# A change to a kernel

A Trainium2 kernel in Tile for eight cores. Each change is traced through the code before it is run; then its result is given, and at the end why.

## The inputs

From the reference program:

~~~python
D_MODEL = 1024
BATCH = 1
SEQ = 1024
DEPTH = 1
HEAD_DIM = 64
ATTN_HEADS = 8
ATTN_WIDTH = ATTN_HEADS * HEAD_DIM
ROPE_DIM = HEAD_DIM // 4
ROPE_THETA = 500000.0
DILATED_PATTERNS = ((128, 1), (512, 4), (2048, 16))
HG_HEADS = 4
HG_EXPAND = 128
HG_VDIM = 128
HG_KDIM = HG_HEADS * HG_EXPAND
HG_WIDTH = HG_HEADS * HG_VDIM
HG_CHUNK = 64
MIX_WIDTH = ATTN_WIDTH + HG_WIDTH
IN_SIZES = (ATTN_WIDTH, ATTN_WIDTH, ATTN_WIDTH, HG_KDIM, HG_KDIM, HG_WIDTH, HG_WIDTH)
IN_COLS = sum(IN_SIZES)
D_FF = 2816
EPS = 1e-6
NEG_INF = -1e30
kernel_name = 'hymba_longnet_hgrn2_macaron_block'
_drawn_inputs = setup_float32
def setup_float32(seed: int = 0) -> dict:
    key = jax.random.key(0)
    ks = jax.random.split(key, 20)
    f32 = jnp.float32
    def nrm(k, shape, fan_in):
        return jax.random.normal(k, shape, f32) * (fan_in ** -0.5)
    def gain(k, shape):
        return 1.0 + 0.02 * jax.random.normal(k, shape, f32)
    return {
        'x': jax.random.normal(ks[0], (BATCH, SEQ, D_MODEL), f32),
        'ffn1_norm': gain(ks[1], (DEPTH, D_MODEL)),
        'ffn1_w1': nrm(ks[2], (DEPTH, D_MODEL, D_FF), D_MODEL),
        'ffn1_w3': nrm(ks[3], (DEPTH, D_MODEL, D_FF), D_MODEL),
        'ffn1_w2': nrm(ks[4], (DEPTH, D_FF, D_MODEL), D_FF),
        'mix_norm': gain(ks[5], (DEPTH, D_MODEL)),
        'w_in': nrm(ks[6], (DEPTH, D_MODEL, IN_COLS), D_MODEL),
        'q_norm': gain(ks[7], (DEPTH, HEAD_DIM)),
        'k_norm': gain(ks[8], (DEPTH, HEAD_DIM)),
        'hg_lb_logits': 0.1 * jax.random.normal(ks[9], (DEPTH + 1, HG_KDIM), f32),
        'hg_out_norm': gain(ks[10], (DEPTH, HG_VDIM)),
        'w_out': nrm(ks[11], (DEPTH, MIX_WIDTH, D_MODEL), MIX_WIDTH),
        'ffn2_norm': gain(ks[12], (DEPTH, D_MODEL)),
        'ffn2_w1': nrm(ks[13], (DEPTH, D_MODEL, D_FF), D_MODEL),
        'ffn2_w3': nrm(ks[14], (DEPTH, D_MODEL, D_FF), D_MODEL),
        'ffn2_w2': nrm(ks[15], (DEPTH, D_FF, D_MODEL), D_FF),
    }
def setup_float32(seed=0):
    import zlib
    import numpy as np
    out = dict(_drawn_inputs(seed))
    spreads = {}
    factors = {'ffn1_norm': 5.018,
     'mix_norm': 3.17,
     'q_norm': 8.0,
     'k_norm': 8.0,
     'hg_out_norm': 6.46,
     'ffn2_norm': 7.812}
    for name, (base, spread) in spreads.items():
        noise = np.random.default_rng([zlib.crc32(name.encode()), seed]).standard_normal(out[name].shape)
        drawn = base * np.exp(spread * noise) if base else spread * noise
        out[name] = __import__('jax').numpy.asarray(drawn.astype(out[name].dtype))
    for name, factor in factors.items():
        out[name] = (out[name] * factor).astype(out[name].dtype)
    return out
def setup_inputs():
    return {k: jnp.asarray(v).astype(jnp.bfloat16) for k, v in setup_float32(0).items()}
~~~

## The kernel

This version passes the check below.

~~~python
import math
import ml_dtypes
import numpy as np
import concourse.bass as bass
import concourse.tile as tile
from concourse import mybir
from concourse.libnrt import PhysicalAddress, get_dma_mask_from_physical
from concourse.replica_groups import logical_to_physical_core_id
BF = mybir.dt.bfloat16
F32 = mybir.dt.float32
ALU = mybir.AluOpType
ACTF = mybir.ActivationFunctionType
GROUP = [list(range(8))]
EPS = 1e-6
S = 1024
D = 1024
FL = 1408
NJ = FL // 128
def input_shard_spec():
    return {
        "ffn1_w1": (None, None, "hbm"),
        "ffn1_w3": (None, None, "hbm"),
        "ffn1_w2": (None, "hbm", None),
        "ffn2_w1": (None, None, "hbm"),
        "ffn2_w3": (None, None, "hbm"),
        "ffn2_w2": (None, "hbm", None),
    }
def _constants():
    bf = ml_dtypes.bfloat16
    c = {}
    blk = np.kron(np.eye(2), np.ones((64, 64)))
    rot = np.zeros((128, 128), np.float32)
    for b in (0, 64):
        for i in range(8):
            rot[b + i + 8, b + i] = -1.0
            rot[b + i, b + i + 8] = 1.0
    s_, t_ = np.meshgrid(np.arange(128), np.arange(128), indexing="ij")
    mask = (s_ // 64 == t_ // 64) & (s_ <= t_)
    c["pack"] = np.concatenate([blk, rot, mask], axis=1).astype(bf)
    inv = np.float32(500000.0) ** (-np.arange(0, 16, 2, dtype=np.float32) / np.float32(16))
    ang = np.arange(S, dtype=np.float32)[None, :] * inv[:, None].astype(np.float32)
    c["rope"] = np.concatenate([np.concatenate([f(ang)] * 2) for f in (np.cos, np.sin)], axis=1).astype(np.float32)
    d = np.arange(128)[:, None] - (np.arange(S)[None, :] - 896)
    cnt = (
        ((d >= 0) & (d <= 128)).astype(np.float64)
        + ((d >= 0) & (d <= 512) & (d % 4 == 0))
        + ((d >= 0) & (d % 16 == 0))
    )
    c["logc"] = np.where(cnt > 0, np.log(np.maximum(cnt, 1)), -1e30).astype(bf)
    return c
def kernel(tc, ins, outs):
    nc = tc.nc
    out = outs[0]
    con = {k: nc.inline_tensor(v, name="c_" + k) for k, v in _constants().items()}
    with tc.sbuf_pool(name="sb", bufs=1) as sb, tc.sbuf_pool(name="wk", bufs=1) as wk, \
            tc.psum_pool(name="ps", bufs=1) as pp:
        with tc.manual_schedule(engines={mybir.EngineType.SP, mybir.EngineType.Pool}):
            _body(tc, nc, ins, out, con, sb, wk, pp)
def _body(tc, nc, ins, out, con, sb, wk, pp):
    mm, act, dve, pool = nc.tensor.matmul, nc.scalar.activation, nc.vector, nc.gpsimd
    cnt = [0]
    def nm(s):
        cnt[0] += 1
        return f"{s}{cnt[0]}"
    BANKS = {"bk": 3, "n": 1, "mx": 4}
    def psum(shape, tag, dt=F32):
        return pp.tile(shape, dt, name=nm(tag), tag=tag, bufs=BANKS[tag])
    def tmp(shape, dt, tag, bufs=1):
        return wk.tile(shape, dt, name=nm(tag), tag=tag, bufs=bufs)
    w_in = ins["w_in"]
    pid = nc.sync.partition_id()
    par = (pid // 2) * 2 + 1 - pid % 2
    head = pid // 2
    recvY = [sb.tile([128, 512], BF, name=f"recvY{c}") for c in range(2)]
    hA = [wk.tile([128, 8, 512], BF, name=f"hA{c}", tag=f"hA{c}", bufs=1) for c in range(2)]
    mr = [sb.tile([128, 8, 64], BF, name=f"mr{c}") for c in range(2)]
    h2 = [sb.tile([128, 2, 8, 64], BF, name=f"h2{c}") for c in range(2)]
    recvZ = [sb.tile([128, 512], BF, name=f"recvZ{c}") for c in range(2)]
    oT = [sb.tile([128, 8, 256], BF, name=f"oT{h}") for h in range(2)]
    PIECES = (((0, 512), (512, 512)), ((0, 256), (256, 256), (512, 256), (768, 256)))
    oAll = [nc.dram_tensor(f"oAll{o}", [8, 64, w], BF) for o, w in PIECES[0]]
    shared = [t[:] for t in recvY + hA + mr] + [t[:, 1] for t in h2] + [t[:] for t in recvZ]
    shared += [o[:, :, :] for o in oAll] + [t[:] for t in oT]
    nwr = sb.tile([32, 128], BF, name="nwr")
    ident = sb.tile([128, 128], BF, name="ident")
    pack = sb.tile([128, 3, 128], BF, name="pack")
    blk, rotT, mask = (pack[:, i] for i in range(3))
    rope = sb.tile([128, 2, S], F32, name="rope")
    cos, sin = rope[:, 0], rope[:, 1]
    logc = sb.tile([128, S], BF, name="logc")
    onesb = sb.tile([128, 128], BF, name="onesb")
    ones = sb.tile([128, 128], BF, name="ones")
    eps = sb.tile([128, 1], F32, name="eps")
    one1 = sb.tile([128, 1], F32, name="one1")
    nwa = sb.tile([8, 128], BF, name="nwa")
    nc.scalar.dma_start(out=nwa[:], in_=ins["ffn1_norm"][0].rearrange("(k p) -> k p", p=128))
    xo = tmp([128, 2, D], BF, "k4", 2)
    x3 = ins["x"][0].rearrange("(c r) d -> c r d", c=2)
    apid = nc.scalar.partition_id()
    apar = (apid // 2) * 2 + 1 - apid % 2
    nc.sync.dma_start(out=xo[:, 0], in_=x3[:, bass.ds(pid * 64, 64), :])
    nc.scalar.dma_start(out=xo[:, 1], in_=x3[:, bass.ds(apar * 64, 64), :])
    nc.scalar.preload_act_table_set("natural_log_exp_and_others")
    pool.memset(ident[:], 0.0)
    pool.affine_select(out=ident[:], in_=ident[:], compare_op=ALU.not_equal, fill=1.0, base=0,
                       pattern=[[-1, 128]], channel_multiplier=1)
    dve.memset(nwr[:], 0.0)
    dve.memset(ones[:], 1.0)
    dve.memset(onesb[:], 1.0)
    dve.memset(onesb[0:64], 0.0)
    dve.memset(eps[:], EPS)
    dve.memset(one1[:], 1.0)
    ahead = apid // 2
    nc.scalar.dma_start(out=nwr[25:27, :], in_=ins["hg_lb_logits"][:, bass.ds(ahead * 128, 128)])
    for i, n in ((1, "mix_norm"), (2, "ffn2_norm")):
        pool.dma_start(out=nwr[i * 8:(i + 1) * 8, :], in_=ins[n][0].rearrange("(k p) -> k p", p=128))
    pool.dma_start(out=nwr[24:25, 0:64], in_=ins["q_norm"][0:1, :])
    pool.dma_start(out=nwr[24:25, 64:128], in_=ins["k_norm"][0:1, :])
    pool.dma_start(out=nwr[27:28, :], in_=ins["hg_out_norm"][0:1, :])
    pool.dma_start(out=nwr[28:29, 0:64], in_=ins["hg_out_norm"][0:1, 64:128])
    pool.dma_start(out=nwr[28:29, 64:128], in_=ins["hg_out_norm"][0:1, 0:64])
    qT = sb.tile([128, S], BF, name="qT")
    kT = sb.tile([128, S], BF, name="kT")
    va = sb.tile([128, 8, 64], BF, name="va")
    ibd = sb.tile([128, 8, 2, 64], BF, name="ibd")
    itk = sb.tile([128, 8, 64], BF, name="itk")
    stf = [sb.tile([128, 9, 64], F32, name="stf0")] * 2
    pool.memset(ibd[:], 0.0)
    pool.memset(stf[0][:, 0], 0.0)
    pool.memset(rope[:, 0], 1.0)
    pool.memset(rope[:, 1], 0.0)
    ident2 = sb.tile([128, 128], BF, name="ident2")
    CB = ((0, 256), (256, 384), (640, 384), (1024, 384))
    FW = {1: {}, 2: {}}
    def load_up(n, bi):
        o, w = CB[bi]
        for nmw in ("w1", "w3"):
            t = wk.tile([128, 8, w], BF, name=nm(nmw), tag=f"{nmw}b{bi}", bufs=1)
            nc.sync.dma_start(
                out=t[:], in_=ins[f"ffn{n}_{nmw}"][0, :, o:o + w].rearrange("(k p) f -> p k f", p=128))
            for jj in range(w // 128):
                FW[n][nmw, o // 128 + jj] = t[:, :, jj * 128:(jj + 1) * 128]
    def load_down(n):
        w2 = wk.tile([128, NJ, D], BF, name=nm("w2"), tag="w2", bufs=1)
        for d0 in (0, 512):
            nc.sync.dma_start(
                out=w2[:, :, d0:d0 + 512],
                in_=ins[f"ffn{n}_w2"][0, :, d0:d0 + 512].rearrange("(j p) d -> p j d", p=128))
        FW[n]["w2"] = w2
    for bi in range(4):
        load_up(1, bi)
    load_down(1)
    def col_slice(t, lo, base, n):
        nc.sync.dma_start(out=t[:, :, lo:lo + n],
                          in_=w_in[0, :, bass.ds(base, n)].rearrange("(k p) f -> p k f", p=128))
    wqk = sb.tile([128, 8, 128], BF, name="wqk")
    whf = sb.tile([128, 8, 128], BF, name="whf")
    whq = sb.tile([128, 8, 128], BF, name="whq")
    wvi = sb.tile([128, 8, 128], BF, name="wvi")
    tick = sb.tile([1, 8], BF, name="tick")
    col_slice(wqk, 0, pid * 64, 64)
    col_slice(wqk, 64, pid * 64 + 512, 64)
    col_slice(whf, 0, head * 128 + 2048, 128)
    col_slice(whq, 0, head * 128 + 1536, 128)
    col_slice(wvi, 0, pid * 64 + 1024, 64)
    col_slice(wvi, 64, pid * 64 + 2560, 64)
    def after(i, ap):
        nc.sync.dma_start(out=tick[:, i:i + 1], in_=ap)
    nw = sb.tile([128, 32], F32, name="nw")
    na = sb.tile([128, 8], F32, name="na")
    xT = sb.tile([128, 8, 128], BF, name="xT")
    xw = tmp([128, 8, 256], BF, "k4", 2)
    sq1 = tmp([128, 8, 256], BF, "hx")
    nap = psum([128, 8], "n", BF)
    nc.tensor.transpose(nap[:], nwa[:], ident[0:8, 0:8])
    dve.tensor_copy(na[:], nap[:])
    for g in range(4):
        tp = psum([128, 2, 256], "bk", BF)
        for kk in range(2):
            for o in range(2):
                k = g * 2 + kk
                nc.tensor.transpose(tp[:, kk, o * 128:(o + 1) * 128], xo[:, o, k * 128:(k + 1) * 128], ident[:])
        for kk in range(2):
            k = g * 2 + kk
            dve.tensor_scalar(xw[:, k], tp[:, kk], na[:, k:k + 1], None, ALU.mult)
        act(sq1[:, g * 2:g * 2 + 2], tp[:], ACTF.Square)
        act(xT[:, g * 2:g * 2 + 2], tp[:, :, 0:128], ACTF.Copy)
    def rstd_from(ss, shape, n, rtag="nf"):
        r = tmp(shape, F32, rtag, 7 if rtag == "f512" else 3)
        act(r[:], ss, ACTF.Ln, scale=1.0 / n, bias=eps[0:shape[0]])
        act(r[:], r[:], ACTF.Exp, scale=-0.5)
        return r
    ssp = psum([128, 256], "n")
    for k in range(8):
        mm(ssp[:], ones[:], sq1[:, k], start=(k == 0), stop=(k == 7))
    hx = tmp([128, 8, 256], BF, "hx")
    r1 = rstd_from(ssp[:], [128, 256], D)
    for g in range(4):
        gs = slice(g * 2, g * 2 + 2)
        dve.tensor_tensor(hx[:, gs], xw[:, gs], r1[:].unsqueeze(1).to_broadcast([128, 2, 256]), ALU.mult)
    def sw1(h1, shape):
        xc = tmp(shape, F32, "sg", 4)
        e = tmp(shape, F32, "sg", 4)
        dve.tensor_scalar(xc[:], h1, -40.0, None, ALU.max)
        act(e[:], xc[:], ACTF.Exp, scale=-1.0)
        act(e[:], e[:], ACTF.Ln, bias=one1[:])
        act(e[:], e[:], ACTF.Exp, scale=-1.0)
        return xc, e
    def sw2(xc, e, h3, dst):
        dve.tensor_tensor(xc[:], xc[:], e[:], ALU.mult)
        dve.tensor_tensor(dst, xc[:], h3, ALU.mult)
    def swiglu(h1, h3, dst, shape):
        xc, e = sw1(h1, shape)
        sw2(xc, e, h3, dst)
    with tc.collective(replica_groups=GROUP, shared_outs=shared, sems=24) as cc:
        sems = list(cc.sems)
        def pair_send(dst, src):
            s_ = sems.pop()
            n = 0
            for arm in tc.SwitchCoreId([mybir.EngineType.Pool], n=128):
                pa = PhysicalAddress.from_phys(logical_to_physical_core_id(arm.logical ^ 1, arm.node_id_4))
                m = get_dma_mask_from_physical(arm.pa.phys, pa.phys)
                n = max(n, bin(m).count("1"))
                cc.remote_dma(dst, src, remote_sem=s_, pid=pa.pnc, routing_id=pa.rid, dma_engine_mask=m)
            cc.wait_inc(s_, n, acquire=[dst])
        def bcast(dst, src, repeat=None, rearrange=None):
            s_ = sems.pop()
            kw = {"repeat": repeat} if repeat else {"rearrange": rearrange}
            inc = cc.remote_dma_broadcast_einops(dst, src, remote_sem=s_, **kw)
            cc.wait_inc(s_, inc, acquire=[dst])
        a1 = tmp([128, NJ, 256], BF, "a")
        a1v = a1[:].rearrange("p j (o c t) -> p j c o t", o=2, c=2)
        xTv = xT[:].rearrange("p k (c t) -> p c k t", c=2)
        hxv = hx[:].rearrange("p k (o c t) -> p k c o t", o=2, c=2)
        def up1(j):
            src = xw if j < 2 else hx
            ph = psum([128, 2, 256], "mx" if j % 2 else "bk")
            for i, w in enumerate(("w1", "w3")):
                for k in range(8):
                    mm(ph[:, i], FW[1][w, j][:, k], src[:, k], start=(k == 0), stop=(k == 7))
            if j < 2:
                hr = tmp([128, 2, 256], F32, "nf", 3)
                dve.tensor_tensor(hr[:], ph[:], r1[:].unsqueeze(1).to_broadcast([128, 2, 256]), ALU.mult)
                ph = hr
            swiglu(ph[:, 0], ph[:, 1], a1[:, j], [128, 256])
        def up_mm(n, j0, j1, rhs, tag):
            ph = psum([128, j1 - j0, 2, 2, 64], tag)
            for jj in range(j1 - j0):
                for i, w in enumerate(("w1", "w3")):
                    for k in range(8):
                        mm(ph[:, jj, i], FW[n][w, j0 + jj][:, k], rhs(k), start=(k == 0), stop=(k == 7))
            return ph
        def up_chunk(n, j0, j1, rhs, dst, tag="bk"):
            nj = j1 - j0
            ph = up_mm(n, j0, j1, rhs, tag)
            swiglu(ph[:, :, 0], ph[:, :, 1], dst, [128, nj, 2, 64])
        for j in range(2):
            up1(j)
        nwp = psum([128, 32], "n", BF)
        nc.tensor.transpose(nwp[:], nwr[:], ident[0:32, 0:32])
        dve.tensor_copy(nw[:], nwp[:])
        qkw = sb.tile([128, 1], F32, name="qkw")
        dve.tensor_scalar(qkw[0:64], nw[0:64, 24:25], 0.125, None, ALU.mult)
        dve.tensor_copy(qkw[64:128], nw[64:128, 24:25])
        lbd = sb.tile([128, 4], F32, name="lbd")
        dve.tensor_tensor(lbd[:, 0:1], nw[:, 26:27], nw[:, 25:26], ALU.subtract)
        dve.tensor_scalar(lbd[:, 0:1], lbd[:, 0:1], 40.0, -40.0, ALU.min, ALU.max)
        act(lbd[:, 1:2], lbd[:, 0:1], ACTF.Exp, scale=-1.0)
        act(lbd[:, 1:2], lbd[:, 1:2], ACTF.Ln, bias=one1[:])
        dve.tensor_tensor(lbd[:, 2:3], lbd[:, 0:1], lbd[:, 1:2], ALU.add)
        lb = sb.tile([128, 1], F32, name="lb")
        lnk = sb.tile([128, 1], F32, name="lnk")
        act(lb[:], lbd[:, 2:3], ACTF.Exp, scale=-1.0)
        dve.tensor_scalar(lnk[:], lbd[:, 1:2], -1.0, None, ALU.mult)
        dve.tensor_scalar(ident2[:], ident[:], 2.0, None, ALU.mult)
        for j in range(2, 8):
            up1(j)
        JA = ((8, 10), (10, 11))
        def up1c(c):
            for j0, j1 in JA:
                up_chunk(1, j0, j1, lambda k: hxv[:, k, c], a1v[:, j0:j1, c], "mx")
        x1 = [sb.tile([128, 8, 64], F32, name=f"x1{c}") for c in range(2)]
        ysend = [tmp([128, 8, 64], BF, "b512", 7) for c in range(2)]
        def w2_part(c):
            ys = []
            for g in range(2):
                y = psum([128, 4, 2, 64], "bk")
                for d in range(4):
                    for j in range(NJ):
                        mm(y[:, d], FW[1]["w2"][:, j, (g * 4 + d) * 128:(g * 4 + d + 1) * 128], a1v[:, j, c],
                           start=(j == 0), stop=(j == NJ - 1))
                gs = slice(g * 4, g * 4 + 4)
                act(ysend[c][:, gs], y[:, :, 1], ACTF.Copy)
                dve.scalar_tensor_tensor(x1[c][:, gs], y[:, :, 0], 0.5, xTv[:, c, gs], ALU.mult, ALU.add)
            pair_send(recvY[c][:], ysend[c][:].rearrange("p k t -> p (k t)"))
        def norm_own(src, dst, wcol):
            xw_ = tmp([128, 8, 64], F32, "nf", 3)
            sq = tmp([128, 8, 64], BF, "nb", 4)
            act(sq[:], src, ACTF.Square)
            dve.tensor_tensor(xw_[:], src, nw[:, wcol:wcol + 8].unsqueeze(2).to_broadcast([128, 8, 64]), ALU.mult)
            ss = psum([128, 64], "n")
            for k in range(8):
                mm(ss[:], ones[:], sq[:, k], start=(k == 0), stop=(k == 7))
            r = rstd_from(ss[:], [128, 64], D)
            dve.tensor_tensor(dst, xw_[:], r[:].unsqueeze(1).to_broadcast([128, 8, 64]), ALU.mult)
        hS = [sb.tile([128, 8, 64], BF, name=f"hS{c}") for c in range(2)]
        def mixnorm(c):
            dve.scalar_tensor_tensor(x1[c][:], recvY[c][:].rearrange("p (k t) -> p k t", k=8), 0.5, x1[c][:],
                                     ALU.mult, ALU.add)
            norm_own(x1[c][:], hS[c][:], 8)
            bcast(hA[c][:], hS[c][:].rearrange("p k t -> p (k t)"), repeat="R p f -> S p R f")
        wg = [None, None]
        for i, w in enumerate(("w1", "w3")):
            wg[i] = wk.tile([128, 8, 256], BF, name=f"wg{i}", tag=f"{w}b0", bufs=1)
            nc.sync.dma_start(out=wg[i][:], in_=w_in[0, :, 3072 + 256 * i:3328 + 256 * i].rearrange(
                "(k p) f -> p k f", p=128))
        nc.sync.dma_start(out=pack[:], in_=con["pack"].rearrange("p (i m) -> p i m", i=3))
        for b in (0, 64):
            nc.sync.dma_start(out=rope[b:b + 16], in_=con["rope"].rearrange("p (i m) -> p i m", i=2))
        up1c(0)
        w2_part(0)
        mixnorm(0)
        up1c(1)
        w2_part(1)
        after(1, recvY[1][0:1, 0:1])
        nc.sync.dma_start(out=logc[:], in_=con["logc"][:, :])
        load_up(2, 0)
        gate = [sb.tile([128, 4, 2, 64], BF, name=f"gate{c}") for c in range(2)]
        H = slice(64, 128)
        def gate_part(c):
            pg = psum([128, 4, 64], "n")
            for h in range(4):
                for k in range(8):
                    mm(pg[:, h], wg[h // 2][:, k, (h % 2) * 128:(h % 2 + 1) * 128], hS[c][:, k], start=(k == 0), stop=(k == 7))
            xc = tmp([128, 4, 2, 64], F32, "nf", 3)
            e = tmp([128, 4, 2, 64], F32, "nf", 3)
            for s in range(2):
                dve.tensor_scalar(xc[H, :, s], pg[s * 64:(s + 1) * 64], -40.0, None, ALU.max)
            act(e[H], xc[H], ACTF.Exp, scale=-1.0)
            act(e[H], e[H], ACTF.Ln, bias=one1[H])
            act(e[H], e[H], ACTF.Exp, scale=-1.0)
            for s in range(2):
                hc = nw[H, 28 - s:29 - s]
                dve.scalar_tensor_tensor(gate[c][H, :, s], xc[H, :, s], hc, e[H, :, s], ALU.mult, ALU.mult)
        ms = [sb.tile([128, 8, 64], BF, name=f"ms{c}") for c in range(2)]
        def proj(c, w):
            p = psum([128, 512], "bk")
            hv = hA[c][:].rearrange("p r (k t) -> p k r t", k=8)
            for k in range(8):
                mm(p[:], w[:, k], hv[:, k], start=(k == 0), stop=(k == 7))
            return p
        st = [{}, {}]
        wo = [None, None]
        def load_wo(h):
            wo[h] = wk.tile([128, 8, 512], BF, name=f"wo{h}", tag=f"hA{h}", bufs=1)
            for q in range(2):
                nc.sync.dma_start(
                    out=wo[h][q * 64:q * 64 + 64],
                    in_=ins["w_out"][0, q * 512:q * 512 + 512, h * 512:h * 512 + 512].rearrange(
                        "(r p) d -> p r d", p=64))
        def qk_a(c):
            d = st[c]
            cs = slice(c * 512, (c + 1) * 512)
            p = proj(c, wqk)
            d["qw"] = tmp([128, 512], BF, "b512", 7)
            d["qsq"] = tmp([128, 512], BF, "b512", 7)
            act(d["qw"][:], p[:], ACTF.Copy, scale=qkw[:])
            act(d["qsq"][:], p[:], ACTF.Square)
            d["t1"] = tmp([128, 512], F32, "f512", 7)
            dve.scalar_tensor_tensor(d["t1"][:], p[:], qkw[:], cos[:, cs], ALU.mult, ALU.mult)
        def qk_b(c):
            d = st[c]
            cs = slice(c * 512, (c + 1) * 512)
            pss = psum([128, 512], "mx")
            mm(pss[:], blk, d["qsq"][:], start=True, stop=True)
            prt = psum([128, 512], "mx")
            mm(prt[:], rotT, d["qw"][:], start=True, stop=True)
            rs = rstd_from(pss[:], [128, 512], 64, "f512")
            t1 = d["t1"]
            t2 = tmp([128, 512], F32, "f512", 7)
            dve.tensor_tensor(t2[:], prt[:], sin[:, cs], ALU.mult)
            dve.tensor_tensor(t1[:], t1[:], t2[:], ALU.add)
            dve.tensor_tensor(t1[:], t1[:], rs[:], ALU.mult)
            act(kT[0:64, cs], t1[64:128], ACTF.Copy)
            dve.tensor_copy(qT[0:64, cs], t1[0:64])
            dve.tensor_copy(kT[64:128, cs], t1[64:128])
            dve.tensor_tensor(qT[64:128, cs], t1[0:64], qT[0:64, cs], ALU.subtract)
        def vi_a(c):
            p = proj(c, wvi)
            vi = st[c]["vi"] = tmp([128, 512], BF, "b512", 7)
            act(vi[:], p[:], ACTF.Copy)
        def vi_b(c):
            vi = st[c]["vi"]
            tp = psum([128, 4, 128], "mx", BF)
            for i in range(4):
                nc.tensor.transpose(tp[:, i], vi[:, i * 128:(i + 1) * 128], ident[:])
            ks = slice(c * 4, c * 4 + 4)
            dve.tensor_copy(va[:, ks], tp[:, :, 0:64])
            dve.tensor_copy(itk[:, ks], tp[:, :, 64:128])
            act(ibd[0:64, ks, 0], tp[0:64, :, 64:128], ACTF.Copy)
            act(ibd[64:128, ks, 1], tp[64:128, :, 64:128], ACTF.Copy)
        def hf_a(c):
            d = st[c]
            pf = proj(c, whf)
            xc = tmp([128, 512], F32, "f512", 7)
            l1 = d["l1"] = tmp([128, 512], F32, "f512", 7)
            l2 = d["l2"] = tmp([128, 512], F32, "f512", 7)
            dve.tensor_scalar(xc[:], pf[:], -40.0, None, ALU.max)
            act(l2[:], xc[:], ACTF.Exp, scale=-1.0)
            act(l1[:], l2[:], ACTF.Ln, bias=one1[:])
            act(l2[:], l2[:], ACTF.Ln, scale=lb[:], bias=one1[:])
            pool.tensor_tensor(xc[:], l1[:], xc[:], ALU.add)
            d["lx"] = xc
        def hq_a(c):
            d = st[c]
            pq = proj(c, whq)
            d["hq"] = tmp([128, 512], F32, "f512", 7)
            act(d["hq"][:], pq[:], ACTF.Copy)
        def hf_b(c):
            d = st[c]
            l1, l2, lx = d["l1"], d["l2"], d["lx"]
            G = tmp([128, 512], F32, "f512", 7)
            for i in range(8):
                s_ = slice(i * 64, (i + 1) * 64)
                dve.tensor_tensor_scan(G[:, s_], l2[:, s_], l1[:, s_], 0.0, ALU.add, ALU.subtract)
            dec = d["dec"] = tmp([128, 8], F32, "hdec", 2)
            Gv = G[:].rearrange("p (c t) -> p c t", t=64)
            act(l2[:], G[:], ACTF.Exp)
            act(dec[:], Gv[:, :, 63], ACTF.Exp)
            dve.tensor_tensor(lx[:], lx[:], G[:], ALU.add)
            kin = d["kin"] = tmp([128, 512], BF, "b512", 7)
            act(kin[:], lx[:], ACTF.Exp, scale=-1.0, bias=lnk[:])
            qd = d["qd"] = tmp([128, 512], BF, "b512", 7)
            dve.tensor_tensor(qd[:], d["hq"][:], l2[:], ALU.mult)
            kdec = d["kdec"] = tmp([128, 8, 64], BF, "b512", 7)
            dve.tensor_tensor(kdec[:], kin[:].rearrange("p (c t) -> p c t", t=64),
                              dec[:].unsqueeze(2).to_broadcast([128, 8, 64]), ALU.mult)
        def core1(c):
            d = st[c]
            kin, qd, kdec = d["kin"], d["qd"], d["kdec"]
            pa = psum([128, 4, 128], "mx")
            for i in range(4):
                mm(pa[:, i], kin[:, i * 128:(i + 1) * 128], qd[:, i * 128:(i + 1) * 128], start=True, stop=True)
            am = d["am"] = tmp([128, 4, 128], BF, "b512", 7)
            dve.tensor_tensor(am[:], pa[:], mask.unsqueeze(1).to_broadcast([128, 4, 128]), ALU.mult)
            pk = psum([128, 4, 128], "mx", BF)
            for i in range(4):
                nc.tensor.transpose(pk[:, i], kdec[:, 2 * i:2 * i + 2].rearrange("p c t -> p (c t)"), ident[:])
            kd = d["kd"] = tmp([128, 4, 128], BF, "b512", 7)
            act(kd[:], pk[:], ACTF.Copy)
        def core2(c):
            d = st[c]
            dec = d["dec"]
            pst = psum([128, 4, 2, 64], "mx")
            for i in range(4):
                mm(pst[:, i], d["kd"][:, i], ibd[:, c * 4 + i], start=True, stop=True)
            if c:
                dve.tensor_copy(stf[c][:, 0], stf[0][:, 8])
            for n in range(8):
                dve.scalar_tensor_tensor(stf[c][:, n + 1], stf[c][:, n], dec[:, n:n + 1],
                                         pst[:, n // 2, n % 2], ALU.mult, ALU.add)
            pv = d["pv"] = tmp([128, 8, 64], BF, "b512", 7)
            act(pv[:], stf[c][:, 0:8], ACTF.Copy)
        def core3(c):
            d = st[c]
            qd, pv = d["qd"], d["pv"]
            po = psum([64, 512], "mx")
            for i in range(4):
                mm(po[:, i * 128:(i + 1) * 128], itk[:, c * 4 + i], d["am"][:, i], start=True, stop=False,
                   skip_group_check=True)
                for n in (2 * i, 2 * i + 1):
                    t = slice(n * 64, n * 64 + 64)
                    mm(po[:, t], pv[:, n], qd[:, t], start=False, stop=True, skip_group_check=True)
            dve.tensor_copy(ms[c][64:128], po[:].rearrange("p (s t) -> p s t", t=64))
        def att_s(c, i):
            qt = c * 4 + i
            nk = (qt + 1) * 128
            T = tmp([128, 1024], F32, "k4", 2)
            m = tmp([128, 2], F32, "am", 2)
            lo = 896 - 128 * qt
            for h, n0 in enumerate(range(0, nk, 512)):
                n1 = min(nk, n0 + 512)
                pS = psum([128, 512], "mx")
                mm(pS[:, :n1 - n0], qT[:, qt * 128:(qt + 1) * 128], kT[:, n0:n1], start=True, stop=True)
                dve.tensor_tensor_reduce(T[:, n0:n1], pS[:, :n1 - n0], logc[:, lo + n0:lo + n1], 1.0,
                                         m[:, 0:1] if h else -1e30, ALU.add, ALU.max, accum_out=m[:, h:h + 1])
            m = m[:, 1:2] if nk > 512 else m[:, 0:1]
            dve.tensor_scalar(m, m, -1.0, None, ALU.mult)
            P = tmp([128, 1024], BF, "aP", 2)
            den = tmp([128, 1], F32, "ad", 2)
            act(P[:, :nk], T[:, :nk], ACTF.Exp, bias=m, accum_out=den[:])
            st[c]["P", i] = P, den
        def att_d(c, i):
            P, den = st[c]["P", i]
            dve.reciprocal(den[:], den[:])
            dg = st[c]["dg", i] = tmp([128, 128], BF, "adg", 2)
            dve.tensor_scalar(dg[:], ident[:], den[:], None, ALU.mult)
        def att_t(c, i):
            qt = c * 4 + i
            P, den = st[c]["P", i]
            dg = st[c]["dg", i]
            PT = st[c]["PT", i] = tmp([128, 8, 128], BF, "aPT", 2)
            for k0 in range(0, qt + 1, 4):
                k1 = min(qt + 1, k0 + 4)
                pt = psum([128, 4, 128], "mx")
                for k in range(k0, k1):
                    mm(pt[:, k - k0], P[:, k * 128:(k + 1) * 128], dg[:], start=True, stop=True)
                if k0:
                    act(PT[:, k0:k1], pt[:, :k1 - k0], ACTF.Copy)
                else:
                    dve.tensor_copy(PT[:, k0:k1], pt[:, :k1 - k0])
        def att_v(c, i):
            qt = c * 4 + i
            PT = st[c]["PT", i]
            po = psum([64, 2, 64], "mx")
            for k in range(qt + 1):
                mm(po[:].rearrange("p s t -> p (s t)"), va[:, k], PT[:, k], start=(k == 0), stop=(k == qt))
            act(ms[c][0:64, 2 * i:2 * i + 2], po[:], ACTF.Copy)
        x2 = x1
        x2bt = tmp([128, 2, 8, 128], BF, "hx")
        x2b = [x2bt[:, c] for c in range(2)]
        for c in range(2):
            pool.memset(x2b[c][:, :, 64:128], 0.0)
        def a2a(c):
            bcast(mr[c][:], ms[c][:], rearrange="R p S f -> S p R f")
        def own_a1(c):
            d = st[c]
            rec = mr[c][H].rearrange("p (h s) t -> p h s t", s=2)
            rsq = d["rsq"] = tmp([128, 4, 2, 64], BF, "nb", 4)
            act(rsq[:], mr[c][:].rearrange("p (h s) t -> p h s t", s=2), ACTF.Square)
            mg = d["mg"] = tmp([128, 4, 2, 64], F32, "nf", 3)
            dve.tensor_tensor(mg[H], rec, gate[c][H], ALU.mult)
            mx = d["mx"] = tmp([128, 8, 64], BF, "nb", 4)
            act(mx[0:64], mr[c][0:64], ACTF.Copy)
        def own_a2(c):
            d = st[c]
            rsq, mg, mx = d["rsq"], d["mg"], d["mx"]
            ss = psum([128, 4, 64], "n")
            for s in range(2):
                mm(ss[:], onesb[:], rsq[:, :, s], start=(s == 0), stop=(s == 1))
            rr = rstd_from(ss[:], [128, 4, 64], 128)
            dve.tensor_tensor(mx[H].rearrange("p (h s) t -> p h s t", s=2), mg[H],
                              rr[H].unsqueeze(2).to_broadcast([64, 4, 2, 64]), ALU.mult)
        def own_a(c):
            own_a1(c)
            own_a2(c)
        def own_b(c):
            mx = st[c]["mx"]
            xw2 = tmp([128, 8, 64], F32, "nf", 3)
            sq = tmp([128, 8, 64], BF, "nb", 4)
            for g in range(2):
                gs = slice(g * 4, g * 4 + 4)
                po = psum([128, 4, 64], "mx")
                for d in range(4):
                    for r in range(8):
                        mm(po[:, d], wo[g][:, r, d * 128:(d + 1) * 128], mx[:, r],
                           start=(r == 0), stop=(r == 7))
                dve.tensor_tensor(x2[c][:, gs], po[:], x1[c][:, gs], ALU.add)
                act(sq[:, gs], x2[c][:, gs], ACTF.Square)
                dve.tensor_tensor(xw2[:, gs], x2[c][:, gs],
                                  nw[:, 16 + g * 4:20 + g * 4].unsqueeze(2).to_broadcast([128, 4, 64]), ALU.mult)
            st[c]["own"] = xw2, sq
        def own_c(c):
            xw2, sq = st[c]["own"]
            ss = psum([128, 64], "n")
            for k in range(8):
                mm(ss[:], ones[:], sq[:, k], start=(k == 0), stop=(k == 7))
            r = rstd_from(ss[:], [128, 64], D)
            dve.tensor_tensor(h2[c][:, 0], xw2[:], r[:].unsqueeze(1).to_broadcast([128, 8, 64]), ALU.mult)
            pair_send(h2[c][:, 1], h2[c][:, 0])
            pool.tensor_copy(x2b[c][:, :, 0:64], x2[c][:])
        a2t = tmp([128, 2, NJ, 2, 64], BF, "a")
        a2 = [a2t[:, c] for c in range(2)]
        def up2(c, u):
            j0, j1 = 2 * u, min(NJ, 2 * u + 2)
            up_chunk(2, j0, j1, lambda k: h2[c][:, :, k], a2[c][:, j0:j1])
        def down2(c, pi, j0=0, j1=NJ):
            o, w = PIECES[c][pi]
            if j0 == 0:
                pz = psum([128, w], "bk")
                for d in range(w // 128):
                    mm(pz[:, d * 128:(d + 1) * 128], x2b[c][:, o // 128 + d], ident2[:], start=(d == 0), stop=True,
                       skip_group_check=True)
            else:
                pz = st[c]["pz", pi]
            for j in range(j0, j1):
                mm(pz[:], a2[c][:, j].rearrange("p o t -> p (o t)"), FW[2]["w2"][:, j, o:o + w],
                   start=False, stop=(j == NJ - 1), skip_group_check=True)
            st[c]["pz", pi] = pz
        def down2_ev(c, pi):
            o, w = PIECES[c][pi]
            pz = st[c]["pz", pi]
            zs = tmp([128, w], BF, "ob", 3)
            act(zs[64:128], pz[64:128], ACTF.Copy, scale=0.5)
            zp = slice(64 * (o // 512), 64 * (o // 512) + 64)
            rz = recvZ[c][zp, o % 512:o % 512 + w]
            pair_send(rz, zs[64:128])
            st[c]["pz", pi] = pz, rz
        def down2_fin(c, pi):
            o, w = PIECES[c][pi]
            pz, rz = st[c]["pz", pi]
            op = slice((pi % 2) * 64, (pi % 2) * 64 + 64) if c else slice(0, 64)
            ob = tmp([128, w], BF, "ob", 3)
            zo = tmp([128, w], F32, "nf", 3)
            zp = slice(64 * (o // 512), 64 * (o // 512) + 64)
            dve.tensor_scalar(zo[zp], pz[0:64], 0.5, None, ALU.mult)
            dve.tensor_tensor(ob[op], zo[zp], rz, ALU.add)
            rows = out[0, c * 512:(c + 1) * 512, o:o + w]
            if c:
                dst = oT[pi // 2][op]
                bcast(dst, ob[op], repeat="R p f -> S p R f")
                nc.sync.dma_start(out=rows.rearrange("(r p) d -> p r d", p=64), in_=dst)
            else:
                dst = oAll[pi]
                bcast(dst[:, :, :], ob[op], repeat="R p f -> S R p f")
                nc.sync.dma_start(out=rows.rearrange("(r p) d -> r p d", p=64), in_=dst[:, :, :])
        gate_part(0)
        qk_a(0)
        mixnorm(1)
        hf_a(0)
        qk_b(0)
        hq_a(0)
        gate_part(1)
        hf_b(0)
        vi_a(0)
        after(2, hA[1][0:1, 0, 0:1])
        load_wo(0)
        load_up(2, 1)
        load_up(2, 2)
        load_up(2, 3)
        att_s(0, 0)
        att_s(0, 1)
        qk_a(1)
        vi_b(0)
        core1(0)
        att_d(0, 0)
        hf_a(1)
        att_t(0, 0)
        core2(0)
        qk_b(1)
        att_d(0, 1)
        att_t(0, 1)
        att_s(0, 2)
        hq_a(1)
        att_v(0, 0)
        att_v(0, 1)
        att_s(0, 3)
        att_d(0, 2)
        core3(0)
        vi_a(1)
        load_wo(1)
        att_t(0, 2)
        att_d(0, 3)
        att_t(0, 3)
        att_v(0, 2)
        att_v(0, 3)
        a2a(0)
        after(3, mr[0][0:1, 0, 0:1])
        load_down(2)
        own_a(0)
        own_b(0)
        own_c(0)
        hf_b(1)
        att_s(1, 0)
        vi_b(1)
        core1(1)
        att_d(1, 0)
        att_s(1, 1)
        att_t(1, 0)
        core2(1)
        att_v(1, 0)
        att_d(1, 1)
        att_s(1, 2)
        att_t(1, 1)
        core3(1)
        att_v(1, 1)
        att_d(1, 2)
        att_s(1, 3)
        att_t(1, 2)
        att_v(1, 2)
        att_d(1, 3)
        att_t(1, 3)
        att_v(1, 3)
        a2a(1)
        def up2_mm(c, u):
            j0, j1 = 2 * u, min(NJ, 2 * u + 2)
            st[c]["ph", u] = up_mm(2, j0, j1, lambda k: h2[c][:, :, k], "bk")
        def up2_s1(c, u):
            ph = st[c]["ph", u]
            st[c]["sw", u] = sw1(ph[:, :, 0], [128, min(2, NJ - 2 * u), 2, 64])
        def up2_s2(c, u):
            xc, e = st[c]["sw", u]
            sw2(xc, e, st[c]["ph", u][:, :, 1], a2[c][:, 2 * u:min(NJ, 2 * u + 2)])
        for u in range(4):
            up2(0, u)
        with tc.manual_schedule(engines={mybir.EngineType.PE, mybir.EngineType.Activation, mybir.EngineType.DVE}):
            up2_mm(0, 4)
            own_a1(1)
            up2_s1(0, 4)
            own_a2(1)
            up2_s2(0, 4)
            up2_mm(0, 5)
            up2_s1(0, 5)
            down2(0, 0, 0, 8)
            own_b(1)
            up2_s2(0, 5)
            down2(0, 0, 8, NJ)
            own_c(1)
            down2_ev(0, 0)
            down2(0, 1)
            down2_ev(0, 1)
            down2_fin(0, 0)
            down2_fin(0, 1)
        for u in range(6):
            up2(1, u)
        down2(1, 0)
        down2_ev(1, 0)
        down2(1, 1)
        down2_ev(1, 1)
        down2_fin(1, 0)
        down2(1, 2)
        down2_fin(1, 1)
        down2_ev(1, 2)
        down2(1, 3)
        down2_fin(1, 2)
        down2_ev(1, 3)
        down2_fin(1, 3)
~~~

## The check

Each version is built for the chip and then run in the instruction-level simulator with its race detector on. The run must end, and the outputs must be finite and agree with the reference within bounds. A version can fail by a data race, a semaphore race, a deadlock, NaN or inf, wrong values, a read of memory that it has not written, or a refusal by the build. The simulator fills memory that was never written with NaN and refuses most reads of bytes that still belong to an earlier tile. Tile gives a tile its slot at its first write; tiles of one tag take their slots in the order in which the code first writes them, while other ready work may be reordered; a deadlock over slots is found when the kernel is built.

## Change 1, to the kernel above

~~~diff
--- before.py
+++ after.py
@@ -276,55 +276,58 @@
         for j in range(2, 8):
             up1(j)
         JA = ((8, 10), (10, 11))
-        def up1c(c):
-            for j0, j1 in JA:
-                up_chunk(1, j0, j1, lambda k: hxv[:, k, c], a1v[:, j0:j1, c], "mx")
         x1 = [sb.tile([128, 8, 64], F32, name=f"x1{c}") for c in range(2)]
         ysend = [tmp([128, 8, 64], BF, "b512", 7) for c in range(2)]
-        def w2_part(c):
-            ys = []
-            for g in range(2):
-                y = psum([128, 4, 2, 64], "bk")
-                for d in range(4):
-                    for j in range(NJ):
-                        mm(y[:, d], FW[1]["w2"][:, j, (g * 4 + d) * 128:(g * 4 + d + 1) * 128], a1v[:, j, c],
-                           start=(j == 0), stop=(j == NJ - 1))
-                gs = slice(g * 4, g * 4 + 4)
-                act(ysend[c][:, gs], y[:, :, 1], ACTF.Copy)
-                dve.scalar_tensor_tensor(x1[c][:, gs], y[:, :, 0], 0.5, xTv[:, c, gs], ALU.mult, ALU.add)
+        st = [{}, {}]
+        def up1c_mm(c):
+            st[c]["up"] = [up_mm(1, j0, j1, lambda k: hxv[:, k, c], "mx") for j0, j1 in JA]
+        def up1c_s1(c):
+            st[c]["us"] = [sw1(ph[:, :, 0], [128, j1 - j0, 2, 64]) for ph, (j0, j1) in zip(st[c]["up"], JA)]
+        def up1c_s2(c):
+            for (xc, e), ph, (j0, j1) in zip(st[c]["us"], st[c]["up"], JA):
+                sw2(xc, e, ph[:, :, 1], a1v[:, j0:j1, c])
+        def w2_mm(c, g, j0, j1):
+            if j0 == 0:
+                st[c]["y", g] = psum([128, 4, 2, 64], "bk")
+            y = st[c]["y", g]
+            for d in range(4):
+                for j in range(j0, j1):
+                    mm(y[:, d], FW[1]["w2"][:, j, (g * 4 + d) * 128:(g * 4 + d + 1) * 128], a1v[:, j, c],
+                       start=(j == 0 and d == 0), stop=(j == NJ - 1), skip_group_check=True)
+        def w2_ev(c, g):
+            y = st[c]["y", g]
+            gs = slice(g * 4, g * 4 + 4)
+            act(ysend[c][:, gs], y[:, :, 1], ACTF.Copy)
+            dve.scalar_tensor_tensor(x1[c][:, gs], y[:, :, 0], 0.5, xTv[:, c, gs], ALU.mult, ALU.add)
+        def y_send(c):
             pair_send(recvY[c][:], ysend[c][:].rearrange("p k t -> p (k t)"))
-        def norm_own(src, dst, wcol):
-            xw_ = tmp([128, 8, 64], F32, "nf", 3)
-            sq = tmp([128, 8, 64], BF, "nb", 4)
-            act(sq[:], src, ACTF.Square)
-            dve.tensor_tensor(xw_[:], src, nw[:, wcol:wcol + 8].unsqueeze(2).to_broadcast([128, 8, 64]), ALU.mult)
-            ss = psum([128, 64], "n")
-            for k in range(8):
-                mm(ss[:], ones[:], sq[:, k], start=(k == 0), stop=(k == 7))
-            r = rstd_from(ss[:], [128, 64], D)
-            dve.tensor_tensor(dst, xw_[:], r[:].unsqueeze(1).to_broadcast([128, 8, 64]), ALU.mult)
         hS = [sb.tile([128, 8, 64], BF, name=f"hS{c}") for c in range(2)]
-        def mixnorm(c):
+        def mn1(c):
             dve.scalar_tensor_tensor(x1[c][:], recvY[c][:].rearrange("p (k t) -> p k t", k=8), 0.5, x1[c][:],
                                      ALU.mult, ALU.add)
-            norm_own(x1[c][:], hS[c][:], 8)
+            sq = st[c]["nsq"] = tmp([128, 8, 64], BF, "nb", 4)
+            act(sq[:], x1[c][:], ACTF.Square)
+            xw_ = st[c]["nxw"] = tmp([128, 8, 64], F32, "nf", 3)
+            dve.tensor_tensor(xw_[:], x1[c][:], nw[:, 8:16].unsqueeze(2).to_broadcast([128, 8, 64]), ALU.mult)
+        def mn_ss(c):
+            ss = st[c]["nss"] = psum([128, 64], "n")
+            for k in range(8):
+                mm(ss[:], ones[:], st[c]["nsq"][:, k], start=(k == 0), stop=(k == 7))
+        def mn2(c):
+            r = rstd_from(st[c]["nss"][:], [128, 64], D)
+            dve.tensor_tensor(hS[c][:], st[c]["nxw"][:], r[:].unsqueeze(1).to_broadcast([128, 8, 64]), ALU.mult)
             bcast(hA[c][:], hS[c][:].rearrange("p k t -> p (k t)"), repeat="R p f -> S p R f")
+        nc.sync.dma_start(out=pack[:], in_=con["pack"].rearrange("p (i m) -> p i m", i=3))
+        for b in (0, 64):
+            nc.sync.dma_start(out=rope[b:b + 16], in_=con["rope"].rearrange("p (i m) -> p i m", i=2))
+        after(1, recvY[1][0:1, 0:1])
         wg = [None, None]
         for i, w in enumerate(("w1", "w3")):
             wg[i] = wk.tile([128, 8, 256], BF, name=f"wg{i}", tag=f"{w}b0", bufs=1)
             nc.sync.dma_start(out=wg[i][:], in_=w_in[0, :, 3072 + 256 * i:3328 + 256 * i].rearrange(
                 "(k p) f -> p k f", p=128))
-        nc.sync.dma_start(out=pack[:], in_=con["pack"].rearrange("p (i m) -> p i m", i=3))
-        for b in (0, 64):
-            nc.sync.dma_start(out=rope[b:b + 16], in_=con["rope"].rearrange("p (i m) -> p i m", i=2))
-        up1c(0)
-        w2_part(0)
-        mixnorm(0)
-        up1c(1)
-        w2_part(1)
-        after(1, recvY[1][0:1, 0:1])
+        after(2, hA[1][0:1, 0, 0:1])
         nc.sync.dma_start(out=logc[:], in_=con["logc"][:, :])
-        load_up(2, 0)
         gate = [sb.tile([128, 4, 2, 64], BF, name=f"gate{c}") for c in range(2)]
         H = slice(64, 128)
         def gate_part(c):
@@ -349,7 +352,6 @@
             for k in range(8):
                 mm(p[:], w[:, k], hv[:, k], start=(k == 0), stop=(k == 7))
             return p
-        st = [{}, {}]
         wo = [None, None]
         def load_wo(h):
             wo[h] = wk.tile([128, 8, 512], BF, name=f"wo{h}", tag=f"hA{h}", bufs=1)
@@ -361,20 +363,25 @@
         def qk_a(c):
             d = st[c]
             cs = slice(c * 512, (c + 1) * 512)
-            p = proj(c, wqk)
+            p = d.get("pqk") or proj(c, wqk)
             d["qw"] = tmp([128, 512], BF, "b512", 7)
             d["qsq"] = tmp([128, 512], BF, "b512", 7)
             act(d["qw"][:], p[:], ACTF.Copy, scale=qkw[:])
             act(d["qsq"][:], p[:], ACTF.Square)
             d["t1"] = tmp([128, 512], F32, "f512", 7)
             dve.scalar_tensor_tensor(d["t1"][:], p[:], qkw[:], cos[:, cs], ALU.mult, ALU.mult)
+        def qk_mm(c):
+            d = st[c]
+            pss = d["pss"] = psum([128, 512], "mx")
+            mm(pss[:], blk, d["qsq"][:], start=True, stop=True)
+            prt = d["prt"] = psum([128, 512], "mx")
+            mm(prt[:], rotT, d["qw"][:], start=True, stop=True)
         def qk_b(c):
             d = st[c]
             cs = slice(c * 512, (c + 1) * 512)
-            pss = psum([128, 512], "mx")
-            mm(pss[:], blk, d["qsq"][:], start=True, stop=True)
-            prt = psum([128, 512], "mx")
-            mm(prt[:], rotT, d["qw"][:], start=True, stop=True)
+            if "pss" not in d:
+                qk_mm(c)
+            pss, prt = d["pss"], d["prt"]
             rs = rstd_from(pss[:], [128, 512], 64, "f512")
             t1 = d["t1"]
             t2 = tmp([128, 512], F32, "f512", 7)
@@ -401,7 +408,7 @@
             act(ibd[64:128, ks, 1], tp[64:128, :, 64:128], ACTF.Copy)
         def hf_a(c):
             d = st[c]
-            pf = proj(c, whf)
+            pf = d.get("phf") or proj(c, whf)
             xc = tmp([128, 512], F32, "f512", 7)
             l1 = d["l1"] = tmp([128, 512], F32, "f512", 7)
             l2 = d["l2"] = tmp([128, 512], F32, "f512", 7)
@@ -614,16 +621,45 @@
                 dst = oAll[pi]
                 bcast(dst[:, :, :], ob[op], repeat="R p f -> S R p f")
                 nc.sync.dma_start(out=rows.rearrange("(r p) d -> r p d", p=64), in_=dst[:, :, :])
+        with tc.manual_schedule(engines={mybir.EngineType.PE, mybir.EngineType.Activation, mybir.EngineType.DVE}):
+            up1c_mm(0)
+            up1c_s1(0)
+            w2_mm(0, 0, 0, 8)
+            w2_mm(0, 1, 0, 8)
+            up1c_s2(0)
+            w2_mm(0, 0, 8, NJ)
+            w2_ev(0, 0)
+            w2_mm(0, 1, 8, NJ)
+            w2_ev(0, 1)
+            y_send(0)
+            up1c_mm(1)
+            up1c_s1(1)
+            w2_mm(1, 0, 0, 8)
+            mn1(0)
+            up1c_s2(1)
+            mn_ss(0)
+            w2_mm(1, 1, 0, 8)
+            mn2(0)
+            w2_mm(1, 0, 8, NJ)
+            w2_ev(1, 0)
+            w2_mm(1, 1, 8, NJ)
+            w2_ev(1, 1)
+            y_send(1)
+            st[0]["pqk"] = proj(0, wqk)
+            qk_a(0)
+            st[0]["phf"] = proj(0, whf)
+            mn1(1)
+            mn_ss(1)
+            qk_mm(0)
+            mn2(1)
+            hf_a(0)
+            hq_a(0)
+            vi_a(0)
+            qk_b(0)
         gate_part(0)
-        qk_a(0)
-        mixnorm(1)
-        hf_a(0)
-        qk_b(0)
-        hq_a(0)
         gate_part(1)
         hf_b(0)
-        vi_a(0)
-        after(2, hA[1][0:1, 0, 0:1])
+        load_up(2, 0)
         load_wo(0)
         load_up(2, 1)
         load_up(2, 2)
~~~

### Trace

1. The hunks, in order.
   - `up1c`, `w2_part`, `norm_own` and `mixnorm` are split into pieces: tags "mx", "sg", "bk", "nb", "nf", "n", a1 and recvY/hA. `st` moves up.
   - The SP DMAs are reordered: pack and rope first, then `after(1, ...)`, the wg loads, `after(2, hA[1]...)` and logc. `load_up(2, 0)` leaves this place.
   - `qk_a`/`hf_a` may take a stored projection, and `qk_mm` is split off `qk_b`.
   - A manual PE/Activation/DVE block, placed after the definitions it uses, now runs the up, w2 and mixnorm work. `load_up(2, 0)` follows `hf_b(0)`.

2. W2 accumulation. `start=(j == 0 and d == 0)` on a `[128, 4, 2, 64]` F32 tile, 4*2*64*4 = 2048 bytes, one whole bank. First trip d=0, j=0 clears the bank's bits on all four quadrants. At d=1, j=0 the bits of its columns are clear, so the write overwrites; j=1..7 accumulate. The second call, j=8..10, never starts and adds on set bits. The Trainium skill's PSUM page gives exactly this idiom: `first_mm` only on the first matmul in the bank, with groups on disjoint columns. The other y tile is in another slot, so nothing clears between the halves. The values are right.

3. Does "bk" (3) cycle? First writes: y00, y01, y10, y11, pqk, phf, then the hq and vi projections. y11 needs y00, evacuated by `w2_ev(0, 0)` earlier; pqk needs y01, evacuated earlier; phf needs y10, whose `w2_ev(1, 0)` is earlier; hq needs y11, also earlier; vi needs pqk, read in `qk_a(0)`. Every release comes earlier in code order, and the three engines follow that order.

4. Tags "mx", "sg", "n", "nf".
   - "mx": two tiles per c, four in all, then pss and prt reuse those of c=0 after `up1c_s2(0)`.
   - "sg": four tiles per c, freed by `up1c_s2(0)` before `up1c_s1(1)`.
   - "n": `mn_ss(1)` follows `mn2(0)`, which reads ss(0); pg follows `mn2(1)`.
   - "nf": nxw0, r0, nxw1, r1 over three slots; the fourth takes nxw0's slot after `mn2(0)`. All close.

5. "f512" (7): t1, then xc, l1, l2, then hq, then rs and t2 make seven, and G in `hf_b(0)` is the eighth, after `qk_b(0)` has released t1, rs and t2. "b512" (7): ysend0, ysend1, qw, qsq, vi, kin, qd; kdec is the eighth and takes a slot freed by ysend0 or by `qk_mm(0)`. No cycle.

6. Semaphores. Pops before: Y0, hA0, Y1, hA1. Now `y_send(0)`, `mn2(0)`, `y_send(1)`, `mn2(1)`: the same order and count, each wait on its own popped semaphore.

7. Pool, kept in code order. `x2bt = tmp([128, 2, 8, 128], BF, "hx")` has its memsets in the definitions part, now ahead of the block that still reads hx through `hxv[:, k, c]`. "hx" has one buffer. Is that a deadlock? The memset waits for the last hx read, in `up1c_mm(1)`. Pool then holds `y_send(0)` behind it. PE reaches `up1c_mm(1)` through `up1c_mm(0)` and the four `w2_mm(0, ...)` calls; those need ACT and DVE work and the weights that SP loads, nothing from Pool behind the memset, and `mn1(0)`, the first consumer of recvY[0], stands after `up1c_s1(1)`. So PE finishes the hx reads without Pool, the memset runs, and the send follows. This delays but does not cycle.

8. SP, kept in code order. `def after(i, ap): nc.sync.dma_start(out=tick[:, i:i + 1], in_=ap)` is a read of ap. Who writes `recvY[1]` before `after(1, recvY[1][0:1, 0:1])`? Its only writer is `pair_send(recvY[c][:], ...)` for c=1. In the earlier text, `w2_part(1)` stood just above `after(1, ...)`, so the read depended on the arrival. Now `y_send(1)` is in the block after the definitions it uses, hundreds of lines below. Dependences follow the order of tracing, so the read precedes the write: it does not wait for the arrival and finds bytes that nothing has written. recvY comes from pool "sb" and no memset touches it.

9. The same for `after(2, hA[1][0:1, 0, 0:1])`. hA[1] is written only by the `bcast(hA[c][:], ...)` of `mn2(1)`. Earlier, `mixnorm(1)` stood above it; now the read comes first, so this read names bytes the kernel has not filled. Could being in `shared` count as a write? The list only hands the views to `tc.collective`; no printed line fills them.

10. Does the peer's write race with those reads? The later send's destination is the same tile, and the earlier read is recorded as a local access before it; how the readiness handshake carries that is not printed. Either way the read stands in the code before the send that brings the data.

11. Other SP moves. wg takes tag w1b0/w3b0 after `up1(0)` and `up1(1)` have read the earlier tiles. `load_up(2, 0)` takes it after both `gate_part` calls have read wg. `load_wo(0)` needs hA0's readers, the wqk, whf, whq and wvi projections, all earlier. rope and pack are written before their readers. `d.get("pqk") or proj(c, wqk)` gives the stored tile for c=0 and a fresh one for c=1; `"pss" not in d` covers c=1.

12. Weighing. The arithmetic, the slots and the semaphore order hold. The two pacing reads of step 8 and step 9 stand in the code before their only writers, so a read of never-written bytes is forecast, met early on SP. The remaining doubt is whether the copy into tick, which no compute reads, is caught as such a read; a race with the peer's write ranks behind it.

Verdict before the run: it reads memory that it has not written, or goes out of bounds (chance of passing: 12 in 100).

### Result

The version read memory that it had not written, or went out of bounds.

~~~text
concourse.bass_interp.WorkerFailure: Worker process crashed during simulation: 1 (exit code 1), 2 (exit code 1), 3 (exit code 1), 4 (exit code 1), 5 (exit code 1), 6 (exit code 1), 7 (exit code 1), 8 (exit code 1)
Worker 1 raised RuntimeError: Attempt to read data for sbuf tensor recvY1_108 (id: 7) accessed memory that's uninitialized
(The other workers' errors are in this exception's `raised`, and on stderr.)
~~~

## Trying a fix

Steps 8 and 9 found this fault. The message's recvY1 is the buffer of `after(1, recvY[1][0:1, 0:1])`, now traced before `y_send(1)`; all eight workers crashed, and worker 1's error is printed. `after(2, hA[1][0:1, 0, 0:1])` has the same slip before `mn2(1)`. Each pacing read must follow its writer.

~~~diff
--- before.py
+++ after.py
@@ -321,12 +321,10 @@
         for b in (0, 64):
             nc.sync.dma_start(out=rope[b:b + 16], in_=con["rope"].rearrange("p (i m) -> p i m", i=2))
-        after(1, recvY[1][0:1, 0:1])
         wg = [None, None]
-        for i, w in enumerate(("w1", "w3")):
-            wg[i] = wk.tile([128, 8, 256], BF, name=f"wg{i}", tag=f"{w}b0", bufs=1)
-            nc.sync.dma_start(out=wg[i][:], in_=w_in[0, :, 3072 + 256 * i:3328 + 256 * i].rearrange(
-                "(k p) f -> p k f", p=128))
-        after(2, hA[1][0:1, 0, 0:1])
-        nc.sync.dma_start(out=logc[:], in_=con["logc"][:, :])
+        def load_wg():
+            for i, w in enumerate(("w1", "w3")):
+                wg[i] = wk.tile([128, 8, 256], BF, name=f"wg{i}", tag=f"{w}b0", bufs=1)
+                nc.sync.dma_start(out=wg[i][:], in_=w_in[0, :, 3072 + 256 * i:3328 + 256 * i].rearrange(
+                    "(k p) f -> p k f", p=128))
         gate = [sb.tile([128, 4, 2, 64], BF, name=f"gate{c}") for c in range(2)]
         H = slice(64, 128)
@@ -646,4 +644,6 @@
             w2_ev(1, 1)
             y_send(1)
+            after(1, recvY[1][0:1, 0:1])
+            load_wg()
             st[0]["pqk"] = proj(0, wqk)
             qk_a(0)
@@ -653,4 +653,6 @@
             qk_mm(0)
             mn2(1)
+            after(2, hA[1][0:1, 0, 0:1])
+            nc.sync.dma_start(out=logc[:], in_=con["logc"][:, :])
             hf_a(0)
             hq_a(0)
~~~

Both reads now follow the sends that announce their data, so they wait for the arrivals. The wg loads still precede `gate_part(0)`, and logc still precedes `att_s(0, 0)`. Nothing in the manual block needs a load queued behind the two waits, since pack and rope stay ahead. Slots and semaphore pops keep their counts. The remaining risk is a second fault in the block that the early crash hid. Chance of passing: 82 in 100.

The patched version passed the check.

The run confirms that both pacing reads, once traced behind the sends that fill their buffers, wait for the arrivals, and that the hx memset on Pool closes no cycle; the patched version was not run on a chip. The patch cures the fault. It gives up only the early, unpaced start of the wg and logc loads and keeps the interleaving of the change. No run tested the `after(2, ...)` hunk alone.

## Why change 1 failed

Tile derives dependences from the order in which the code accesses a tile, and an announced wait holds later accesses of its `acquire=` buffer, not earlier ones. The rule comes from the code and the settled `wait_inc` behaviour. In the passing kernel `w2_part(1)` and `mixnorm(1)`, traced above the two reads, protected them.

On a chip (not run) `tick` is never read, so stale bytes there change no output. The lost pacing lets the `wg` and `logc` loads start earlier, which touches no value. Likely only the checker objects; whether the early read could meet the peer's write does not matter to `tick` either.

The trace in hindsight. The forecast was right. Step 8 decided it. The result settles the doubt of step 12, whether a copy into unused `tick` counts as such a read: it does.

Step 5's count holds: the `f512` tiles before G are t1, xc, l1, l2, hq, rs and t2, which makes seven, so G is the eighth. Step 7 holds too: the patched version leaves the memset where it stood and passes.

Step 9's second read, of `hA[1]`, was not reported in the failing run; the patched version moves it behind `mn2(1)`. Step 10 rested on an unprinted handshake and stays open for the failing version.

To carry over. When definitions and calls are separated so that the producers move down the file, check every DMA or other read left behind in the definitions part: where it needs the new data, its tile's writer and, if a peer fills the tile, the `wait_inc` that acquires it must still be traced before it.
